# A change to a kernel

A Trainium2 kernel in Tile. Each change is traced through the code before it is run; then its result is given, and at the end why.

## The inputs

From the reference program:

~~~python
D_MODEL = 1024
BATCH = 1
SEQ = 256
DEPTH = 1
CHUNK = 64
GLA_HEADS = 4
GLA_DK = 64
GLA_DV = 128
GLA_GATE_RANK = 16
GLA_TAU = 16.0
ATT_HEADS = 8
ATT_DH = 64
IDX_HEADS = 8
IDX_DH = 32
TOPK_MAX = 256
Q_BLOCK = CHUNK
REL_BUCKETS = 32
REL_MAX_DIST = 128
N_GROUPS = 4
EXPERTS_PER_GROUP = 8
N_EXPERTS = N_GROUPS * EXPERTS_PER_GROUP
EXPERT_TOPK = 2
D_EXPERT = 128
EPS = 1e-6
GLA_QK_W = GLA_HEADS * GLA_DK
GLA_V_W = GLA_HEADS * GLA_DV
ATT_W = ATT_HEADS * ATT_DH
IDX_Q_W = IDX_HEADS * IDX_DH
SPLITS = (GLA_QK_W, GLA_QK_W, GLA_V_W, GLA_V_W, GLA_GATE_RANK, ATT_W, ATT_W, ATT_W, IDX_Q_W, IDX_DH, IDX_HEADS, D_MODEL, D_MODEL)
D_IN = 2 * GLA_QK_W + 2 * GLA_V_W + GLA_GATE_RANK + 3 * ATT_W + IDX_Q_W + IDX_DH + IDX_HEADS + 2 * D_MODEL
HEAD_DIM = 64
N_HEADS_FOX = 8
N_HEADS_DIL = 8
D_FOX = N_HEADS_FOX * HEAD_DIM
D_DIL = N_HEADS_DIL * HEAD_DIM
D_MIX = D_FOX + D_DIL
D_PROJ = 3 * D_FOX + 3 * D_DIL + N_HEADS_FOX
BLOCK = 128
ROPE_THETA = 10000.0
NEG = -1e30
def setup_inputs(seed=0):
    out = dict(first_inputs(seed))
    for name, value in second_inputs(seed + 1).items():
        if name != "x":
            out[name + "_2"] = value
    return out
def setup_inputs(seed=0):
    import zlib
    import numpy as np
    out = dict(_drawn_inputs(seed))
    spreads = {}
    factors = {'g_gla': 3.052,
     'g_q': 8.0,
     'g_k': 4.145,
     'b_re': 8.0,
     'q_norm_fox_2': 4.034,
     'q_norm_dil_2': 3.678,
     'k_norm_dil_2': 3.412,
     'out_norm_fox_2': 10.774,
     'out_norm_dil_2': 11.099,
     'b_router_group_2': 15.439,
     'b_router_expert_2': 27.009,
     'norm_ffn_2': 5.396}
    for name, (base, spread) in spreads.items():
        noise = np.random.default_rng([zlib.crc32(name.encode()), seed]).standard_normal(out[name].shape)
        drawn = base * np.exp(spread * noise) if base else spread * noise
        out[name] = jnp.asarray(drawn.astype(out[name].dtype))
    for name, factor in factors.items():
        out[name] = (out[name] * factor).astype(out[name].dtype)
    return out
~~~

## The kernel

This version passes the check below. Parts that the changes do not touch are left out, as marked.

~~~python
import math
from collections import deque
from contextlib import ExitStack
import ml_dtypes
import numpy as np
import concourse.bass as bass
import concourse.tile as tile
from concourse import mybir
from concourse._compat import with_exitstack
F32 = mybir.dt.float32
F32R = mybir.dt.float32r
BF16 = mybir.dt.bfloat16
# ... lines 13 to 17 left out
P = 128
T = 256
NT = 2
D = 1024
EPS = 1e-6
NEG = -1e30
CAP = 32
# ... lines 25 to 28 left out
WCOLS = 4096
# ... lines 30 to 36 left out
        self.at, self.parts, self.n = {}, [], 0
# ... lines 38 to 42 left out
        self.at[name] = (self.n, a.shape[1])
# ... lines 44 to 49 left out
def t5_bucket(rel):
    half, exact = 16, 8
# ... lines 52 to 61 left out
    def feat(name, shape=(8, P)):
# ... lines 63 to 82 left out
    same = (i[:, None] // 64) == (i[None, :] // 64)
# ... lines 84 to 122 left out
def two_blocks(ctx: ExitStack, tc: tile.TileContext, A: dict, at: dict, out: bass.AP):
    nc = tc.nc
    const = ctx.enter_context(tc.tile_pool(name="const", bufs=1))
    more = ExitStack()
    stream_a = ctx.enter_context(tc.tile_pool(name="stream_a", bufs=1))
    psum = ctx.enter_context(tc.tile_pool(name="psum", bufs=1, space=PSUM))
    slots = deque([(stream_a, N_STREAM)] * N_STREAM)
# ... lines 130 to 132 left out
        for _ in range(n):
            slots.insert(where, (pool, n))
    def keep_stream(where):
        pool = ctx.enter_context(tc.tile_pool(name="stream_k", bufs=1))
# ... lines 137 to 152 left out
    def open_phase(name, level="outer"):
        close_phase(level)
        pools[level] = stacks[level].enter_context(tc.tile_pool(name=name, bufs=1, side="right"))
    def bank(name="ps", bufs=4):
        return psum.tile([P, 512], F32, name=name, tag=name, bufs=bufs)
    def acc():
        return bank("acc", 4)
    def wtile(shape, dt=F32, *, tag, bufs, level=None):
        pool = const if level == "const" else pools[level or "outer"]
        return pool.tile(shape, dt, name=tag, tag=tag, bufs=bufs)
    def t4(shape, dt=F32):
        return wtile(shape, dt, tag="b4", bufs=b4[0], level="mid")
    def t5(shape, dt=F32):
        return wtile(shape, dt, tag="b5", bufs=2, level="misc")
    X = const.tile([P, NT, D], F32, name="X")
    packs = {}
    def load_pack(name, level="const"):
# ... lines 170 to 174 left out
    for tt in range(NT):
# ... lines 176 to 187 left out
    ident = con("ident")
# ... lines 189 to 195 left out
        ps = acc()
        for _ in range(n):
# ... lines 198 to 203 left out
    def wload(src, off, nk, n, step=8):
# ... lines 205 to 212 left out
    def split(v):
# ... lines 214 to 217 left out
        for tag in ("whi", "wlo"):
            t = wtile([P, 512], F32R, tag=tag, bufs=4)[:, :n]
            r.append(t if len(v.shape) == 2 else t.rearrange("p (k n) -> p k n", n=v.shape[2]))
# ... lines 221 to 223 left out
        with tc.high_priority(offset=SPLIT_AHEAD):
            turn[1] = nc.scalar.activation(r[0], v, AF.Copy)
# ... lines 226 to 235 left out
    def tok(tt):
        return slice(tt * P, (tt + 1) * P)
    def gemm_tok(ws, hT, accs, then=None):
        for k in range(8):
# ... lines 240 to 242 left out
            for w, ac in zip(ws, accs):
                wh, wl = split(w[:, k, :])
                products([(ac[tt][:, :w.shape[2]], [h[:, k, tok(tt)] for h in hT], (wh, wl), False, k == 0, k == 7, {})
                          for tt in range(NT)])
    def gemm_feat(w, hT, accs):
        for k in range(8):
            wh, wl = split(w[:, k, :])
            sl = [slice(b * P, (b + 1) * P) for b in range(4)]
            products([(accs[b // 2][:, (b % 2) * T:(b % 2 + 1) * T], (wh[:, sl[b]], wl[:, sl[b]]),
                       [h[:, k, :] for h in hT], True, k == 0 and b % 2 == 0, k == 7, {"skip_group_check": True})
                      for b in range(4)])
    def project(src, c0, ns, hT, then=None, step=8):
        ws = [wload(src, 8 * (c0 + sum(ns[:i])), 8, n, step) for i, n in enumerate(ns)]
        ac = [[acc() for _ in range(NT)] for _ in ns]
        gemm_tok(ws, hT, ac, then)
# ... lines 258 to 264 stand in the diff
        nc.vector.tensor_mul(t, y, y)
        nc.vector.tensor_mul(t, t, v)
        nc.vector.tensor_scalar(t, t, -0.5, 1.5, op0=OP.mult, op1=OP.add)
        nc.vector.tensor_mul(y, y, t)
        return y
    def token_rstd(r):
        ss = wtile([P, 2, NT], tag="ss", bufs=2)
        for c in range(2):
            for tt in range(NT):
                junk = wtile([P, 512], tag="sq", bufs=2, level="const")
                nc.scalar.activation(junk, X[:, tt, c * 512:(c + 1) * 512], AF.Square, accum_out=ss[:, c, tt:tt + 1])
        nc.vector.tensor_add(ss[:, 0], ss[:, 0], ss[:, 1])
        r.append(rsqrt_mean(ss[:, 0], NT, 1.0 / D))
    def to_feat(g):
        hi = wtile([P, 8, T], F32R, tag="aT_hi", bufs=1, level="inner")
        lo = wtile([P, 8, T], F32R, tag="aT_lo", bufs=1, level="inner")
        for kp in range(0, 8, 2):
            ps = bank()
            for tt in range(NT):
                for kk in range(2):
                    nc.tensor.transpose(ps[:, kk * T + tt * P:kk * T + (tt + 1) * P],
                                        X[:, tt, (kp + kk) * P:(kp + kk + 1) * P], ident)
            for kk in range(2):
                k = kp + kk
                s = ps[:, kk * T:(kk + 1) * T]
                nc.scalar.activation(hi[:, k, :], s, AF.Copy, scale=g[:, k:k + 1])
# ... lines 291 to 293 left out
    def scaled(dst, src, s):
        nc.scalar.activation(dst, src, AF.Copy, scale=s)
    def head_norm(ps2, rstd):
        q = t4([P, NT, 512])
        ss = wtile([P, NT, 8], tag="hss", bufs=2)
        for tt in range(NT):
            sq = wtile([P, 512], tag="sq", bufs=2, level="const")
            nc.scalar.activation(sq, ps2[tt], AF.Square, scale=rstd[:, tt:tt + 1])
            nc.vector.reduce_sum(ss[:, tt, :], sq.rearrange("p (h d) -> p h d", h=8), axis=AX.X)
        rs = rsqrt_mean(ss.rearrange("p t h -> p (t h)"), 16, 1.0 / 64)
        for tt in range(NT):
# ... lines 305 to 325 left out
        ps = bank()
# ... lines 327 to 342 left out
    def scores(tt, qT, kT, add_psum, add_sbuf, expo):
# ... lines 344 to 347 left out
        for prs in groups:
# ... lines 349 to 367 left out
            for s, pair in enumerate(prs):
                for r in range(2):
# ... lines 370 to 373 left out
                    done.append((h, prob, r, s))
        return tt, done, sm
    def values(scored, v):
        tt, done, sm = scored
# ... lines 378 to 380 left out
        o = bank()
        for b in range(0, len(todo), 4):
            ps = bank()
            for q, ((h, prob, r, s), kt) in enumerate(todo[b:b + 4]):
                nc.tensor.transpose(ps[:, q * P:(q + 1) * P], prob[:, r, s, tok(kt)], ident)
            pT = wtile([P, 512], tag="pT", bufs=2, level="const")
            if b % 8:
                nc.scalar.activation(pT, ps, AF.Copy)
            else:
                nc.vector.tensor_copy(pT, ps)
            for q, ((h, prob, r, s), kt) in enumerate(todo[b:b + 4]):
                nc.tensor.matmul(o[:, h * 64:(h + 1) * 64], pT[:, q * P:(q + 1) * P],
                                 v[:, kt, h * 64:(h + 1) * 64], start=kt == 0, stop=kt == tt)
        on = wtile([P, 512], tag="on", bufs=2, level="const")
        nc.vector.tensor_mul(on.rearrange("p (h d) -> p h d", h=8), o.rearrange("p (h d) -> p h d", h=8),
                             rc[:, :, None].to_broadcast([P, 8, 64]))
        return on
# ... lines 398 to 401 left out
    class Route:
        def __init__(self, g, wr, fast):
            self.fast = fast
            self.w = wtile([P, 8, 36], tag="wrg", bufs=1)
            nc.sync.dma_start(self.w.rearrange("p k n -> p (k n)"), A[wr])
            self.g = con(g)
            self.ss = wtile([P, 2, NT], tag="rss", bufs=1, level="const")
# ... lines 409 to 416 stand in the diff
                tc.keep_in_program_order(
                    nc.gpsimd.tensor_mul(self.w, self.w, self.g[:, :, None].to_broadcast([P, 8, 36])))
            xs = X[:, tt, c * 512:(c + 1) * 512]
            ps = bank()
            for k in range(4):
                nc.tensor.transpose(ps[:, k * P:(k + 1) * P], xs[:, k * P:(k + 1) * P], ident)
            h = wtile([P, 512], tag="pT", bufs=2, level="const")
            nc.vector.tensor_copy(h, ps)
            junk = wtile([P, 512], tag="sq", bufs=2, level="const")
            nc.scalar.activation(junk, xs, AF.Square, accum_out=self.ss[:, c, tt:tt + 1])
            for k in range(4):
# ... lines 428 to 437 stand in the diff
    r_ = []
    w = wload(w_in, 8 * IDX, 8, IDX_W, 2)
    load_pack("m1", "misc")
    ek = t4([P, A["ek"].shape[1]])
    packs["ek"] = ek
    nc.sync.dma_start(ek, A["ek"])
    load_pack("ck")
    before_b = const.tile([P, P], BF16, name="before_b")
    causal_b = const.tile([P, P], BF16, name="causal_b")
    relT = wtile([P, 512], tag="sq", bufs=2, level="const")
    dram = ctx.enter_context(tc.tile_pool(name="scratch", bufs=1, space=bass.MemoryType.DRAM))
    rel_d = dram.tile([8, 512], F32, name="rel_d")
    relB = wtile([P, 8, T], tag="relB", bufs=1, level="misc")
    a2 = [acc(), acc()]
# ... lines 452 to 454 left out
    ki = wtile([P, NT, 4, 32], tag="ki", bufs=1, level="misc")
    wi = wtile([P, NT, 8], tag="wi", bufs=1, level="misc")
    for tt in range(NT):
# ... lines 458 to 462 left out
    for tt in range(NT):
        ps = bank()
        for j in range(2):
            nc.tensor.transpose(ps[:, j * P:(j + 1) * P], qi[:, tt, j * P:(j + 1) * P], ident)
        nc.tensor.transpose(ps[:, 2 * P:3 * P], ki[:, tt].rearrange("p a d -> p (a d)"), ident)
        nc.scalar.activation(idxT[:, :, tok(tt)], ps[:, :3 * P].rearrange("p (j t) -> p j t", j=3), AF.Copy)
    masks = []
    for tt in range(NT):
        Kn = P * (tt + 1)
        sc = wtile([P, T], tag="score", bufs=2, level="misc")
        bk = [bank() for _ in range(4)]
        for j in range(2):
            for r in range(4):
                nc.tensor.matmul(bk[r][:, j * T:j * T + Kn], idxT[32 * r:32 * r + 32, j, tok(tt)],
# ... lines 477 to 488 left out
        for _ in range(8):
# ... lines 490 to 492 left out
        mk = wtile([P, T], BF16, tag="selmask", bufs=2, level="misc")
# ... lines 494 to 496 left out
    ps = bank()
# ... lines 498 to 509 left out
        ps = bank()
# ... lines 511 to 513 left out
    nc.gpsimd.tensor_copy(before_b, con("before"))
# ... lines 515 to 522 left out
    for tt in range(NT):
        scaled(vb[:, tt, :], a2[tt], rstd[:, tt:tt + 1])
    attT = [t4([P, 4, T], F32R) for _ in range(2)]
    for tt in range(NT):
        on = values(scores(tt, qTd, kTd, add_sel, add_rel, neg_max), vb)
# ... lines 528 to 532 left out
    for tt in range(NT):
# ... lines 534 to 537 left out
    ps = bank()
    for tt in range(NT):
# ... lines 540 to 543 left out
    for tt in range(NT):
        nc.tensor.matmul(zp[:, tt * T:(tt + 1) * T], alrT[:17, tok(tt)], con("wa2")[:17, :], start=True, stop=True)
    la = wtile([P, NT, 256], tag="la", bufs=1, level="misc")
    e = wtile([P, 512], tag="sq", bufs=2, level="const")
# ... lines 548 to 555 left out
    for tt in range(NT):
        nc.tensor.matmul(dp[:, tt * T:(tt + 1) * T], con("after"), la[:, tt, :], start=True, stop=True)
    ed = wtile([P, 512], tag="sq", bufs=2, level="const")
# ... lines 559 to 562 left out
    for tt in range(NT):
# ... lines 564 to 568 left out
        for tt in range(NT):
# ... lines 570 to 574 left out
    ps = bank()
    for pair in range(2):
        for tt in range(NT):
# ... lines 578 to 582 left out
    for tt in range(NT):
        scaled(vg[:, tt, :], a2[tt], rstd[:, tt:tt + 1])
    U = [bank() for _ in range(2)]
    for tt in range(NT):
# ... lines 587 to 604 left out
    for tt in range(NT):
# ... lines 606 to 613 left out
    for r in range(2):
        sq = wtile([P, 512], tag="sq", bufs=2, level="const")
# ... lines 616 to 622 left out
    for tt in range(NT):
        og = wtile([P, 512], tag="on", bufs=2, level="const")
# ... lines 625 to 635 left out
    for tt in range(NT):
        nc.gpsimd.tensor_mul(diag[:, tok(tt)], ident, rstd[:, tt:tt + 1].to_broadcast([P, P]))
    ps = bank()
# ... lines 639 to 661 left out
    route = Route("g_ffn", "wr1", True)
    wo.append(wload(A["w_out"], WCOLS, 8, 512))
    def xh(tt, c):
        return X[:, tt, c * 512:(c + 1) * 512]
    def mixed(b):
        ps = bank()
# ... lines 668 to 672 left out
        mm = wtile([P, 2, T], tag="on", bufs=2, level="const")
# ... lines 674 to 677 left out
        nc.scalar.activation(mh[:, b], m, AF.Copy)
        nc.vector.tensor_sub(ml[:, b], m, mh[:, b].bitcast(F32))
    def out_step(c, b, xo):
        wh, wl = split(wo[c][:, b, :])
        products([(xo[tt], (mh[:, b, tok(tt)], ml[:, b, tok(tt)]), (wh, wl), False, b == 0, b == 7, {})
                  for tt in range(NT)])
    xo = [[acc() for _ in range(NT)] for _ in range(2)]
# ... lines 685 to 687 left out
    route.room()
# ... lines 689 to 691 left out
    for b in range(8):
        out_step(1, b, xo[1])
        if b == 1:
            for tt in range(NT):
                nc.vector.tensor_add(xh(tt, 0), xh(tt, 0), xo[0][tt])
        if b == 3:
            route.part(0, 0)
        if b == 5:
            route.part(1, 0)
    for tt in range(NT):
        nc.vector.tensor_add(xh(tt, 1), xh(tt, 1), xo[1][tt])
        route.part(tt, 1)
    def moe(route, gI, br, wgate, wup, wdown, wlast, F, final, total):
        lp, ss, gI = route.lp, route.ss, con(gI)
        nc.vector.tensor_add(ss[:, 0], ss[:, 0], ss[:, 1])
        rstd = rsqrt_mean(ss[:, 0], NT, 1.0 / D)
# ... lines 708 to 716 stand in the diff
        R = range(NT)
        L, v4, eq, em, mk = (small(n, NT, c) for n, c in (("L", 36), ("v4", 4), ("eq", 4), ("em", 32), ("mk", 32)))
        gm, m4 = (small(n, NT, 1) for n in ("gm", "m4"))
        m8, mr = (small(n, NT, 8) for n in ("m8", "mr"))
        nc.gpsimd.memset(mr, 3e38)
        for tt in R:
            nc.vector.scalar_tensor_tensor(L[:, tt], lp[:, tt * 36:(tt + 1) * 36], rstd[:, tt:tt + 1], con(br),
                                           op0=OP.mult, op1=OP.add)
        nc.vector.reduce_max(gm, L[:, :, :4], axis=AX.X)
        nc.vector.tensor_tensor(eq, L[:, :, :4], gm.to_broadcast([P, NT, 4]), op=OP.is_equal)
        nc.vector.tensor_mul(eq, eq, con("rev4")[:, None, :].to_broadcast([P, NT, 4]))
        nc.vector.reduce_max(m4, eq, axis=AX.X)
        nc.vector.tensor_tensor(v4, eq, m4.to_broadcast([P, NT, 4]), op=OP.is_lt)
        nc.vector.scalar_tensor_tensor(em.rearrange("p t (g e) -> p t g e", g=4),
                                       v4[:, :, :, None].to_broadcast([P, NT, 4, 8]), NEG,
                                       L[:, :, 4:].rearrange("p t (g e) -> p t g e", g=4), op0=OP.mult, op1=OP.add)
        for tt in R:
            nc.vector.max(out=m8[:, tt], in_=em[:, tt])
        nc.vector.tensor_copy(mr[:, :, :2], m8[:, :, :2])
        for tt in R:
            nc.vector.match_replace(out=mk[:, tt], in_to_replace=mr[:, tt], in_values=em[:, tt], imm_value=-3e38)
        nc.vector.tensor_scalar(Ab, mk, -2e38, None, op0=OP.is_lt)
        pp = bank()
# ... lines 740 to 742 left out
        nc.tensor.matmul(pp[:, 32:64], ones_b, Ab[:, 0, :], start=False, stop=True)
        nc.tensor.matmul(pp[:, 64:96], ones_b, Ab[:, 0, :], start=True, stop=False)
        nc.tensor.matmul(pp[:, 64:96], ones_b, Ab[:, 1, :], start=False, stop=True)
        nc.vector.scalar_tensor_tensor(pos, Ab, -4096.0, pp[:, :64].rearrange("p (t e) -> p t e", t=2),
                                       op0=OP.mult, op1=OP.add)
# ... lines 748 to 754 stand in the diff
            return S
        keep_warm(4)
        S0 = select(0)
        n1 = F * 8 // 1024
        n2 = F // 128
        per = 2 * n1 + n2
        pieces = LAST_COLUMNS if n2 == 1 else tuple((r, 1) for r in range(n2))
        def wload_columns(c):
            w, r = stream_tile(), []
            for h, n in pieces:
                v = w[:, h * 1024:(h + n) * 1024]
                nc.sync.dma_start(v, bass.AP(tensor=wlast.tensor, offset=wlast.offset + c * P * WCOLS + h * 1024,
                                             ap=[[WCOLS, P], [1, n * 1024]]))
                r.append(v.rearrange("p (e n) -> p e n", e=4))
            return r
        def chunk(what, g, c):
            if what == 2 and g == 7:
                return wload_columns(c)
            src = (wgate, wup, wdown)[what]
            w = stream_tile()
# ... lines 775 to 780 stand in the diff
            if g < 8:
                order.append((0, g, 0))
            if g:
                order += [(2, g - 1, c) for c in range(n2)]
# ... lines 785 to 787 left out
        def fetch(n):
            while len(ready) < min(n, len(order)):
                if not final and len(ready) == len(order) - N_STREAM - 1:
                    shut_stream()
                ready.append(chunk(*order[len(ready)]))
        def take(*what):
            i = order.index(what)
# ... lines 795 to 801 stand in the diff
            nc.scalar.activation(j4[:, tt], L[:, tt, :4], AF.Exp, bias=ng[:, tt], accum_out=gs[:, tt])
            nc.scalar.activation(j8[:, tt, :2], m8[:, tt, :2], AF.Exp, bias=nm[:, tt], accum_out=den[:, tt])
            nc.scalar.activation(ex[:, tt], em[:, tt], AF.Exp, bias=nm[:, tt])
        tc.keep_in_program_order(nc.scalar.preload_act_table(AF.Silu))
        nc.vector.tensor_mul(f, gs, den)
        nc.vector.reciprocal(f, f)
        for tt in R:
            nc.vector.scalar_tensor_tensor(cw[:, tt, :, 1:], Ab[:, tt].rearrange("p (g e) -> p g e", e=4), f[:, tt],
                                           ex[:, tt].rearrange("p (g e) -> p g e", e=4), op0=OP.mult, op1=OP.mult)
            nc.vector.tensor_copy(cw[:, tt, :, 0], rstd[:, tt:tt + 1].to_broadcast([P, 8]))
        most = small("most_f", 1)
        nc.vector.reduce_max(most, pp[:, 64:96], axis=AX.X)
        most_i = wtile([P, 1], I32, tag="most", bufs=1)
        nc.vector.tensor_copy(most_i, most)
        def overflow():
# ... lines 817 to 850 stand in the diff
                        if n2 > 1:
                            v = v[:, :, :, bass.ds(s, 1)]
# ... lines 853 to 863 stand in the diff
                        nc.vector.scalar_tensor_tensor(hs, hs, ce[:, tt:tt + 1], pg[:, P:2 * P],
                                                       op0=OP.mult, op1=OP.mult)
# ... lines 866 to 894 stand in the diff
            for kk in range(2):
                todo = [(h, tt) for tt in R for h in H]
                for i, (h, tt) in enumerate(todo):
                    nc.tensor.matmul(ps[:, kk * n:(kk + 1) * n], h[:, tt, kp + kk, :],
                                     S[:, tt].rearrange("p e s -> p (e s)"), start=i == 0, stop=i == len(todo) - 1)
            k = kp % (8 // gn)
            nc.vector.tensor_mul(XT[kp * gn // 8][:, k:k + 2, :], ps[:, :2 * n].rearrange("p (k s) -> p k s", k=2),
                                 gI[:, kp:kp + 2, None].to_broadcast([P, 2, n]))
        def scatter(g, S):
            es = slice(4 * (g % gn), 4 * (g % gn) + 4)
            ps = bank()
            for tt in R:
                nc.tensor.transpose(ps[:, tok(tt)], S[:, tt, es].rearrange("p e s -> p (e s)").bitcast(F32), ident)
# ... lines 908 to 914 stand in the diff
            nc.vector.tensor_mul(sc[:, 4:8], ps[:, T + 1:T + 5], con("owner"))
            nc.vector.reduce_sum(sc[:, 1:2], sc[:, 4:8], axis=AX.X)
            nc.vector.tensor_mul(sc[:, 1:2], sc[:, 1:2], sc[:, 0:1])
            return ST, sc
        def combine(g, ST, yp, col, n):
            yh, yl = (wtile([P, 512], F32R, tag=tag, bufs=2, level="const")[:, :n] for tag in ("sq", "on"))
# ... lines 921 to 931 stand in the diff
            hid = wtile([P, n2, P], tag="on", bufs=2, level="const")
            nc.vector.scalar_tensor_tensor(hid.rearrange("s c p -> s p c"),
                                           gu[1][:, :F].rearrange("s (p c) -> s p c", c=n2), sc[:, 1:2],
                                           sg[:, :F].rearrange("s (p c) -> s p c", c=n2), op0=OP.mult, op1=OP.mult)
            return hid
        def turned(hid):
            ps = bank()
            for c in range(n2):
                nc.tensor.transpose(ps[:, c * P:(c + 1) * P], hid[:, c, :], ident)
            t = wtile([P, 4, P], tag="pT", bufs=2, level="const")
            nc.scalar.activation(t[:, :n2].rearrange("p c s -> p (c s)"), ps[:, :F], AF.Copy)
            return t
        def down(g, hT_, ST):
# ... lines 945 to 951 stand in the diff
                    for hf in range(2):
                        for j in range(4):
# ... lines 954 to 975 stand in the diff
                overflow()
# ... lines 977 to 989 stand in the diff
                        k = c * kn + kk
                        if i == 0 and fresh and k % 2 == 0 and k < 6:
                            gather(XT, S, k + 2)
                        for j in range(4):
                            mm = nc.tensor.matmul(gu[i][32 * j:32 * j + 32, :F],
                                             XT[k * gn // 8][:, k % (8 // gn), (g % gn) * P + 32 * j:(g % gn) * P + 32 * j + 32],
                                             w[:, j, kk * F:(kk + 1) * F], start=k == 0, stop=k == 7)
                        if i == 0 and c == 0 and kk == kn // 2 - 1 and last:
                            hT_ = turned(last[0])
                    if i == 0 and c == 0 and last:
                        down(g - 1, hT_, last[1])
# ... lines 1001 to 1006 stand in the diff
        down(7, turned(last[0]), last[1])
        if not final:
            more.close()
    moe(route, "g_ffn_i", "br1", A["w_gate"], A["w_up"], A["w_down"], A["w_last"], 128, False, 9)
# ... lines 1011 to 1017 left out
    w_in2 = A["w_in_2"]
# ... lines 1019 to 1022 left out
    def rope_tables(g):
        C = wtile([P, NT, 64], tag="ropeC", bufs=2, level="inner")
        S = wtile([P, NT, 64], tag="ropeS", bufs=2, level="inner")
        cos, sin = (con(n).rearrange("p (t d) -> p t d", t=2) for n in ("cos", "sin"))
        for hf in range(2):
# ... lines 1028 to 1030 left out
            nc.gpsimd.tensor_mul(S[:, :, hf * 32:hf * 32 + 32], sin, go)
        nc.gpsimd.tensor_scalar_mul(S[:, :, :32], S[:, :, :32], -1.0)
        return C, S
    def rope(q, g):
        C, S = rope_tables(g)
        r = t4([P, NT, 512])
        for tt in range(NT):
# ... lines 1038 to 1040 left out
            for hf in range(2):
                nc.vector.tensor_mul(u[:, :, hf * 32:hf * 32 + 32], qv[:, :, 32 - hf * 32:64 - hf * 32],
                                     S[:, tt, None, hf * 32:hf * 32 + 32].to_broadcast([P, 8, 32]))
# ... lines 1044 to 1059 left out
    for tt in range(NT):
# ... lines 1061 to 1067 left out
        junk = wtile([P, 512], tag="sq", bufs=2, level="const")
        feat_split(on, dst, tt, g)
        nc.scalar.activation(junk, on, AF.Square, accum_out=ss[:, tt:tt + 1])
    for tt in range(NT):
        on = values(scores(tt, qTr, kTr, None, add_dil, neg_max), vd)
# ... lines 1073 to 1100 left out
    def add_fox(o, hs, tt, Kn):
        for s, h in enumerate(hs):
            nc.tensor.matmul(o[:, s, :], sel_b[:96, h, :], cb[:96, :Kn], start=s == 0, stop=False,
                             skip_group_check=True)
        nc.tensor.matmul(o[:, :, Kn - P:Kn], ident_b, causal_b[:, None, :].to_broadcast([P, len(hs), P]),
                         start=False, stop=False, skip_group_check=True)
# ... lines 1107 to 1117 left out
    for tt in range(NT):
        scaled(va[:, tt, :], a2[tt], rstd[:, tt:tt + 1])
    wo2 = [wload(A["w_out_2"], (1 - i) * WCOLS, 4, D) for i in range(2)]
    close_phase("inner")
    route = Route("n_ffn", "wr2", False)
    open_stream(2, 3)
    foxT = [wtile([P, 4, T], F32R, tag="foxT", bufs=2) for _ in range(2)]
    fss = wtile([P, NT], tag="dss", bufs=2)
    def out_part(w, src, tts):
        xo = {(tt, c): acc() for tt in tts for c in range(2)}
        for c in range(2):
            for k in range(4):
                wh, wl = split(w[:, k, c * 512:(c + 1) * 512])
                products([(xo[tt, c], [x[:, k, tok(tt)] for x in src], (wh, wl), False, k == 0, k == 3, {})
                          for tt in tts])
        return xo
    def add_out(xo, rs):
        for (tt, c), a in xo.items():
            nc.vector.scalar_tensor_tensor(xh(tt, c), a, rs[:, tt:tt + 1], xh(tt, c), op0=OP.mult, op1=OP.add)
    on = values(scored[1], va)
    out_branch(on, foxT, fss, 1, con("gof"))
    add_out(out_part(wo2[0], dilT, (0, 1)), rsd)
# ... lines 1140 to 1146 stand in the diff
        xo = out_part(wo2[1], foxT, (tt,))
# ... lines 1148 to 1154 stand in the diff
    at = {n: (k, *v) for k, p in packs.items() for n, v in p.at.items()}
    arrays = {"x": a["x"], **{k: p.array() for k, p in packs.items()}}
    i = np.arange(P)
    sel = ((i[:, None] % 32) == np.arange(8)[None, :]) & (i[:, None] < 96)
    arrays["selrow"] = np.repeat(sel, P, 1).astype(ml_dtypes.bfloat16)
    arrays["wr1"] = router(a["w_rg"], a["w_re"].reshape(D, 32))
    arrays["wr2"] = router(a["w_router_group_2"], a["w_router_expert_2"].reshape(4, D, 8).transpose(1, 0, 2).reshape(D, 32))
    for n, k in (("w_in", 8), ("w_br_gla", 4), ("w_br_att", 4), ("w_out", 8), ("w_in_2", 8)):
        arrays[n] = by_column(a[n][0], k, LOADS[n])
# ... lines 1164 to 1171 stand in the diff
    w = a["w_down_2"][0, 28:].reshape(4, P, 4, 4, 256)
    arrays["w_last_2"] = np.ascontiguousarray(w.transpose(3, 1, 2, 0, 4)).reshape(4, P, WCOLS)
    return arrays, at
def kernel(**inputs):
    import concourse.bacc as _bacc
# ... lines 1177 to 1179 left out
    arrays, at = prepare(inputs)
    nc = _bacc.Bacc("TRN2", target_bir_lowering=False, num_devices=1)
    A = {n: nc.dram_tensor(n, v.shape, _mybir.dt.from_np(v.dtype), kind="ExternalInput").ap()
         for n, v in arrays.items()}
    out = nc.dram_tensor("out", (1, T, D), F32, kind="ExternalOutput").ap()
    with _tile.TileContext(nc) as tc:
        two_blocks(tc, A, at, out)
    r = _run(nc, [arrays], core_ids=[0])
    return r.results[0]["out"]
~~~

## The check

Each version is built for the chip and then run in the instruction-level simulator with its race detector on. The run must end, and the outputs must be finite and agree with the reference within bounds. A version can fail by a data race, a semaphore race, a deadlock, NaN or inf, wrong values, a read of memory that it has not written, or a refusal by the build. The simulator fills memory that was never written with NaN and refuses most reads of bytes that still belong to an earlier tile. Tile gives a tile its slot at its first write; tiles of one tag take their slots in the order in which the code first writes them, while other ready work may be reordered; a deadlock over slots is found when the kernel is built.

## Change 1, to the kernel above

~~~diff
--- before.py
+++ after.py
@@ -258,7 +258,7 @@
         return ac if len(ns) > 1 else ac[0]
     def rsqrt_mean(ss, n, scale):
         v, y, t = (wtile([P, 16], tag=tag, bufs=b, level="const")[:, :n]
-                   for tag, b in (("rs_v", 4), ("rs_y", 10), ("rs_t", 4)))
+                   for tag, b in (("rs_v", 2), ("rs_y", 8), ("rs_t", 2)))
         nc.vector.tensor_scalar(v, ss, scale, EPS, op0=OP.mult, op1=OP.add)
         nc.scalar.activation(y, v, AF.Ln)
         nc.scalar.activation(y, y, AF.Exp, scale=-0.5)
@@ -409,8 +409,7 @@
             self.lp, self.first = None, True
         def room(self):
             pool = more.enter_context(tc.tile_pool(name="routed", bufs=1))
-            names = ("H_hi", "H_lo") if self.fast else ("H",)
-            self.H = [pool.tile([P, NT, 8, P], F32R if self.fast else F32, name=n, tag=n, bufs=1) for n in names]
+            self.H = [pool.tile([P, NT, 8, P], F32R, name=n, tag=n, bufs=1) for n in ("H_hi", "H_lo")]
         def part(self, tt, c):
             if self.lp is None:
                 self.lp = bank()
@@ -428,10 +427,10 @@
                 nc.tensor.matmul(self.lp[:, tt * 36:(tt + 1) * 36], h[:, k * P:(k + 1) * P], self.w[:, 4 * c + k, :],
                                  start=self.first, stop=c == 1 and k == 3, skip_group_check=True)
                 self.first = False
-            xv = xs.rearrange("p (q k) -> p k q", k=8)
-            hs = [t[:, tt, :, c * 64:(c + 1) * 64] for t in self.H]
-            nc.scalar.activation(hs[0], xv, AF.Copy)
             if self.fast:
+                xv = xs.rearrange("p (q k) -> p k q", k=8)
+                hs = [t[:, tt, :, c * 64:(c + 1) * 64] for t in self.H]
+                nc.scalar.activation(hs[0], xv, AF.Copy)
                 nc.gpsimd.tensor_sub(hs[1], xv, hs[0].bitcast(F32))
     w_in = A["w_in"]
     hT = to_feat(con("g_mix"))
@@ -708,9 +707,10 @@
         open_phase("moe")
         if len(slots) < total:
             open_stream(total - len(slots), len(slots))
-        H = route.H
-        def small(name, *shape):
-            return wtile([P, *shape], tag=name, bufs=1)
+        H = route.H if route.fast else [X.rearrange("p t (k c) -> p t k c", k=8)]
+        one = 2 if route.fast else 1
+        def small(name, *shape, of=None):
+            return wtile([P, *shape], tag=of or name, bufs=1)
         cw = wtile([P, NT, 8, 5], tag="cw", bufs=1)
         pos = wtile([P, NT, 32], tag="pos", bufs=1)
         Ab = wtile([P, NT, 32], BF16, tag="Ab", bufs=1)
@@ -748,7 +748,7 @@
         gn = 2 if route.fast else 1
         def select(q):
             n = 4 * gn
-            S = wtile([P, NT, n, CAP], F32R if route.fast else F32, tag="S", bufs=2)
+            S = wtile([P, NT, n, CAP], F32R if route.fast else F32, tag="S", bufs=one)
             for tt in R:
                 nc.vector.tensor_tensor(S[:, tt], pos[:, tt, n * q:n * q + n, None].to_broadcast([P, n, CAP]),
                                         con("iota")[:, None, :].to_broadcast([P, n, CAP]), op=OP.is_equal)
@@ -775,6 +775,8 @@
             nc.sync.dma_start(w, bass.AP(tensor=src.tensor,
                                          offset=src.offset + (g * src.shape[1] + c) * P * WCOLS,
                                          ap=[[WCOLS, P], [1, WCOLS]]))
+            if what == 2 and n2 > 1:
+                return [w[:, c_ * 1024:(c_ + 1) * 1024].rearrange("p (e n) -> p e n", e=4) for c_ in range(n2)]
             return w.rearrange("p (e n) -> p e n", e=4)
         order = []
         for g in range(9):
@@ -795,7 +797,7 @@
             fetch(i + 1)
             return ready[i]
         ng, nm, gs, den, f = (small(n, NT, 1) for n in ("ng", "nm", "gs", "den", "f"))
-        j4, j8, ex = (small(n, NT, c) for n, c in (("j4", 4), ("j8", 8), ("ex", 32)))
+        j4, j8, ex = (small(n, NT, c, of=o) for n, c, o in (("j4", 4, "v4"), ("j8", 8, "mr"), ("ex", 32, "mk")))
         nc.vector.tensor_scalar_mul(ng, gm, -1.0)
         nc.vector.tensor_scalar_mul(nm, m8[:, :, 0:1], -1.0)
         for tt in R:
@@ -817,34 +819,35 @@
             count = nc.values_load(most_i[0:1, 0:1], min_val=0, max_val=T,
                                    skip_runtime_bounds_check_because="at most one slot for each token")
             with tc.If(count > CAP):
-                over = wtile([P, NT, 32], tag="over", bufs=1)
+                over = wtile([P, 512], tag="on", bufs=2, level="const")[:, :64].rearrange("p (t e) -> p t e", t=NT)
                 nc.vector.tensor_scalar(over, pos, float(CAP - 4096) - 0.5, None, op0=OP.is_gt)
                 for tt in R:
                     ov = over[:, tt].rearrange("p (g e) -> p g e", e=4)
                     nc.vector.tensor_mul(ov, ov, cw[:, tt, :, 1:])
                     nc.vector.tensor_scalar_mul(over[:, tt], over[:, tt], rstd[:, tt:tt + 1])
-                XD = [wtile([P, 4, T], tag="XT", bufs=2) for _ in range(2)]
-                for kp in range(0, 8, 2):
-                    ps = bank()
-                    h = H[0][:, :, kp:kp + 2, :]
-                    if len(H) > 1:
-                        h = wtile([P, 512], tag="sq", bufs=2, level="const").rearrange("p (t k c) -> p t k c", t=2, k=2)
-                        nc.vector.tensor_add(h, H[0][:, :, kp:kp + 2, :].bitcast(F32), H[1][:, :, kp:kp + 2, :].bitcast(F32))
-                    for kk in range(2):
-                        for tt in R:
-                            nc.tensor.transpose(ps[:, kk * T + tt * P:kk * T + (tt + 1) * P], h[:, tt, kk], ident)
-                    for kk in range(2):
-                        k = kp + kk
-                        nc.vector.tensor_scalar_mul(XD[k // 4][:, k % 4, :], ps[:, kk * T:(kk + 1) * T], gI[:, k:k + 1])
                 W = [wtile([P, 512], tag=tag, bufs=2, level="const") for tag in ("sq", "sq", "pT", "pT")]
                 hs = wtile([P, 512], tag="on", bufs=2, level="const")[:, :P]
-                hT_ = wtile([P, T], tag="ST", bufs=3)
+                hT_ = wtile([P, T], tag="ST", bufs=1 + one)
                 ce = wtile([P, NT], tag="ce", bufs=1)
                 kn = 1024 // F
                 m = min(kn, 4)
                 def part(w, flat, off, ap):
                     nc.gpsimd.dma_start(w, bass.AP(tensor=flat.tensor, offset=flat.offset + off, ap=ap))
-                def hidden_part(g, j, s):
+                def turned_in(tts, XD):
+                    for kp in range(0, 8, 2):
+                        ps = bank()
+                        h = H[0][:, :, kp:kp + 2, :]
+                        if len(H) > 1:
+                            h = wtile([P, 512], tag="sq", bufs=2, level="const").rearrange("p (t k c) -> p t k c", t=2, k=2)
+                            nc.vector.tensor_add(h, H[0][:, :, kp:kp + 2, :].bitcast(F32),
+                                                 H[1][:, :, kp:kp + 2, :].bitcast(F32))
+                        n = len(tts) * P
+                        for kk in range(2):
+                            for i, tt in enumerate(tts):
+                                nc.tensor.transpose(ps[:, kk * n + i * P:kk * n + (i + 1) * P], h[:, tt, kk], ident)
+                        for kk in range(2):
+                            nc.vector.tensor_scalar_mul(XD(kp + kk), ps[:, kk * n:(kk + 1) * n], gI[:, kp + kk:kp + kk + 1])
+                def hidden_part(g, j, s, tts, XD):
                     for i, src in enumerate((wgate, wup)):
                         v = src[bass.ds(g, 1)].rearrange("g c p (e k s f) -> (g c p) e k s f", e=4, k=kn, f=P)
                         v = v[:, bass.ds(j, 1)]
@@ -853,11 +856,11 @@
                         for k in range(0, 8, m):
                             part(W[2 * i + k // 4][:, k % 4 * P:(k % 4 + m) * P].rearrange("p (k f) -> p k f", k=m),
                                  v, (k // kn) * P * WCOLS + k % kn * F, [[WCOLS, P], [F, m], [1, P]])
-                    for tt in R:
+                    for i, tt in enumerate(tts):
                         pg = bank()
                         for q in range(2):
                             for k in range(8):
-                                nc.tensor.matmul(pg[:, q * P:(q + 1) * P], XD[k // 4][:, k % 4, tok(tt)],
+                                nc.tensor.matmul(pg[:, q * P:(q + 1) * P], XD(k)[:, i * P:(i + 1) * P],
                                                  W[2 * q + k // 4][:, k % 4 * P:(k % 4 + 1) * P],
                                                  start=k == 0, stop=k == 7)
                         nc.scalar.activation(hs, pg[:, :P], AF.Silu, scale=rstd[:, tt:tt + 1])
@@ -866,29 +869,41 @@
                         pt = bank()
                         nc.tensor.transpose(pt[:, :P], hs, ident)
                         nc.vector.tensor_copy(hT_[:, tok(tt)], pt[:, :P])
-                    v = wdown[bass.ds(g, 1)].rearrange("g c (s p) (e n) -> g c s p e n", s=n2, e=4)
-                    v = v[:, :, :, :, bass.ds(j, 1)]
                     if n2 > 1:
-                        v = v[:, :, bass.ds(s, 1)]
-                    for c in range(2):
-                        for r in range(n2):
-                            n = P // n2
-                            part(W[c][r * n:(r + 1) * n], v, r * (n // n2) * WCOLS + c * 512,
-                                 [[WCOLS, n // n2], [P * WCOLS, n2], [1, 512]] if n2 > 1
-                                 else [[WCOLS, P], [1, 512]])
-                    for tt in R:
+                        v = wdown[bass.ds(g, 1)].rearrange("g q (s p) (c e n) -> g q s p c e n", s=n2, c=n2, e=4)
+                        v = v[:, :, bass.ds(s, 1), :, :, bass.ds(j, 1)]
+                        for q in range(4):
+                            part(W[q // 2][:, q % 2 * 256:q % 2 * 256 + 256], v, q * P * WCOLS,
+                                 [[WCOLS, P // n2], [1024, n2], [1, 256]])
+                    else:
+                        v = wdown[bass.ds(g, 1)].rearrange("g c p (e n) -> (g c p) e n", e=4)[:, bass.ds(j, 1)]
                         for c in range(2):
-                            py = bank()
-                            nc.tensor.matmul(py, hT_[:, tok(tt)], W[c], start=True, stop=True)
-                            nc.vector.tensor_add(xh(tt, c), xh(tt, c), py)
-                with tc.For_i(0, 8, 1) as g:
-                    with tc.For_i(0, 4, 1) as j:
-                        nc.vector.tensor_copy(ce, over[:, :, bass.ds(g * 4 + j, 1)].rearrange("p t o -> p (t o)"))
-                        if n2 > 1:
-                            with tc.For_i(0, n2, 1) as s:
-                                hidden_part(g, j, s)
-                        else:
-                            hidden_part(g, j, 0)
+                            part(W[c], v, c * 512, [[WCOLS, P], [1, 512]])
+                    for tt in tts:
+                        for c in range(2):
+                            if final:
+                                nc.tensor.matmul(total_[tt][c], hT_[:, tok(tt)], W[c], start=False, stop=True,
+                                                 skip_group_check=True)
+                            else:
+                                py = bank()
+                                nc.tensor.matmul(py, hT_[:, tok(tt)], W[c], start=True, stop=True)
+                                nc.vector.tensor_add(xh(tt, c), xh(tt, c), py)
+                for tts in ((0, 1),) if route.fast else ((0,), (1,)):
+                    if route.fast:
+                        xd = [wtile([P, 4, T], tag="XT", bufs=2) for _ in range(2)]
+                        XD = lambda k: xd[k // 4][:, k % 4]
+                    else:
+                        xd = wtile([P, 8, P], tag="XT", bufs=1)
+                        XD = lambda k: xd[:, k]
+                    turned_in(tts, XD)
+                    with tc.For_i(0, 8, 1) as g:
+                        with tc.For_i(0, 4, 1) as j:
+                            nc.vector.tensor_copy(ce, over[:, :, bass.ds(g * 4 + j, 1)].rearrange("p t o -> p (t o)"))
+                            if n2 > 1:
+                                with tc.For_i(0, n2, 1) as s:
+                                    hidden_part(g, j, s, tts, XD)
+                            else:
+                                hidden_part(g, j, 0, tts, XD)
         def gather(XT, S, kp):
             ps = bank()
             n = gn * P
@@ -908,7 +923,7 @@
             for tt in R:
                 nc.tensor.matmul(ps[:, T:T + 5], S[:, tt, es].rearrange("p e s -> p (e s)").bitcast(F32),
                                  cw[:, tt, g], start=tt == 0, stop=tt == NT - 1)
-            ST = wtile([P, T], F32R, tag="ST", bufs=3)
+            ST = wtile([P, T], F32R, tag="ST", bufs=1 + one)
             nc.scalar.activation(ST, ps[:, :T], AF.Copy)
             sc = wtile([P, 8], tag="sc", bufs=3)
             nc.vector.tensor_copy(sc[:, 0:1], ps[:, T:T + 1])
@@ -921,11 +936,16 @@
             nc.scalar.activation(yh, yp[:, :n], AF.Copy)
             nc.vector.tensor_sub(yl, yp[:, :n], yh.bitcast(F32))
             for tt in R:
-                ps = bank()
+                if final:
+                    ps = total_[tt][col // 512][:, col % 512:col % 512 + n]
+                else:
+                    ps = bank()[:, :n]
                 for i, y in enumerate((yh, yl)):
-                    nc.tensor.matmul(ps[:, :n], ST[:, tok(tt)], y, start=i == 0, stop=i == 1)
+                    nc.tensor.matmul(ps, ST[:, tok(tt)], y, start=i == 0 and (not final or (g == 0 and col % 512 == 0)),
+                                     stop=i == 1, skip_group_check=final)
                 xs = X[:, tt, col:col + n]
-                nc.vector.tensor_add(xs, xs, ps[:, :n])
+                if not final or g == 7:
+                    nc.vector.tensor_add(xs, xs, ps)
                 if final and g == 7:
                     (nc.scalar if col >= 768 else nc.gpsimd).dma_start(out[0, tok(tt), col:col + n], xs)
         def hidden(gu, sg, sc):
@@ -945,7 +965,15 @@
             def step(yp, j, c, w):
                 js = slice(32 * j, 32 * j + 32)
                 nc.tensor.matmul(yp[js], hT_[:, c, js], w, start=c == 0, stop=c == n2 - 1)
-            if g < 7:
+            if n2 > 1:
+                for q in range(4):
+                    w = take(2, g, q)
+                    yp = room()
+                    for c in range(n2):
+                        for j in range(4):
+                            step(yp[:, :256], j, c, w[c][:, j])
+                    combine(g, ST, yp, q * 256, 256)
+            elif g < 7:
                 yp = [acc() for _ in range(2)]
                 for c in range(n2):
                     w = take(2, g, c)
@@ -954,22 +982,16 @@
                             step(yp[hf], j, c, w[:, j, hf * 512:(hf + 1) * 512])
                 for hf in range(2):
                     combine(g, ST, yp[hf], hf * 512, 512)
-            elif n2 == 1:
+            else:
                 for (h, n), w in zip(pieces, take(2, g, 0)):
                     yp = acc()
                     for j in range(4):
                         step(yp[:, :256 * n], j, 0, w[:, j])
                     combine(g, ST, yp, h * 256, 256 * n)
-            else:
-                for q in range(4):
-                    w = take(2, g, q)
-                    yp = acc()
-                    for c in range(n2):
-                        for j in range(4):
-                            step(yp[:, :256], j, c, w[c][:, j])
-                    combine(g, ST, yp, q * 256, 256)
         kn = 1024 // F
         last = None
+        room = bank if final else acc
+        total_ = [[acc() for _ in range(2)] for _ in R] if final else None
         S_next = S0
         for g in range(8):
             if g == 4:
@@ -977,13 +999,13 @@
             fresh = g % gn == 0
             if fresh:
                 S = S_next
-                XT = [wtile([P, 8 // gn, gn * P], tag="XT", bufs=2) for _ in range(gn)]
+                XT = [wtile([P, 8 // gn, gn * P], tag="XT", bufs=one) for _ in range(gn)]
                 gather(XT, S, 0)
-            if g % gn == gn - 1 and g < 7:
+            if route.fast and g % gn == gn - 1 and g < 7:
                 S_next = select((g + 1) // gn)
             gu = []
             for i in range(2):
-                gu.append(acc())
+                gu.append(room())
                 for c in range(n1):
                     w = take(i, g, c)
                     for kk in range(kn):
@@ -1001,6 +1023,8 @@
                 if i == 0:
                     with tc.issue_after(mm.ins):
                         ST, sc = scatter(g, S)
+                    if not route.fast and g < 7:
+                        S_next = select(g + 1)
                     sg = wtile([P, 512], tag="sq", bufs=2, level="const")
                     nc.scalar.activation(sg[:, :F], gu[0][:, :F], AF.Silu, scale=sc[:, 0:1])
             last = (hidden(gu, sg, sc), ST)
@@ -1140,7 +1164,6 @@
     on = values(scored[0], va)
     out_branch(on, foxT, fss, 0, con("gof"))
     close_phase("mid")
-    route.room()
     open_stream(1, len(slots))
     for tt in (1, 0):
         rsf = rsqrt_mean(fss[:, tt:tt + 1], 1, 1.0 / 512)
@@ -1148,7 +1171,7 @@
         for c in range(2):
             nc.vector.scalar_tensor_tensor(xh(tt, c), xo[tt, c], rsf, xh(tt, c), op0=OP.mult, op1=OP.add)
             route.part(tt, c)
-    moe(route, "n_ffn_i", "br2", A["w_gate_2"], A["w_up_2"], A["w_down_2"], A["w_last_2"], 512, True, 10)
+    moe(route, "n_ffn", "br2", A["w_gate_2"], A["w_up_2"], A["w_down_2"], A["w_last_2"], 512, True, 10)
 def prepare(inputs):
     a = {k: np.ascontiguousarray(v) for k, v in inputs.items()}
     packs = tables(a)
@@ -1164,8 +1187,14 @@
     arrays["w_out_2"] = np.concatenate([by_column(h, 4, (D,)) for h in a["w_out_2"].reshape(2, 512, D)], 1)
     for x in ("", "_2"):
         for n in ("w_gate", "w_up", "w_down"):
-            w = a[n + x].reshape(8, 4, P, -1, 1024)
-            arrays[n + x] = np.ascontiguousarray(w.transpose(0, 3, 2, 1, 4)).reshape(8, -1, P, WCOLS)
+            w = a[n + x]
+            if x and n == "w_down":
+                w = w.reshape(8, 4, P, 4, 4, 256).transpose(0, 4, 2, 3, 1, 5)
+            else:
+                if x:
+                    w = w.reshape(32, 8, P, -1).swapaxes(1, 2)
+                w = w.reshape(8, 4, P, -1, 1024).transpose(0, 3, 2, 1, 4)
+            arrays[n + x] = np.ascontiguousarray(w).reshape(8, -1, P, WCOLS)
     w = a["w_down"][0, 28:].reshape(4, P, D)
     arrays["w_last"] = np.concatenate([w[:, :, h * 256:(h + n) * 256].transpose(1, 0, 2).reshape(P, -1)
                                        for h, n in LAST_COLUMNS], 1)[None]
~~~

### Trace

1. The hunks in the diff's order.
 - `rsqrt_mean`: rings rs_v, rs_y, rs_t go to 2, 8, 2.
 - `Route.room` and `Route.part`: H_hi/H_lo are made only on the fast path; the hs copies move under `if self.fast`.
 - `moe` head: H becomes a view of X in the second block; `one` is 2 or 1; `small` gains `of`.
 - `select`: tag S has `one` slots.
 - `chunk`: for n2 > 1 the down weights are returned as a list of 1024-column pieces.
 - j4, j8, ex take the tags of v4, mr, mk.
 - `overflow`: `over` moves from its own tag to "on" (2 slots, const); `turned_in` and the token loop are new; down weights are re-indexed; with `final` the matmuls go to `total_`.
 - `scatter` and hT_: ST has 1 + `one` slots.
 - `combine`: with `final`, PSUM accumulates in four `total_` banks, and X is added at g == 7.
 - `down`: a n2 > 1 branch over four column quarters.
 - Loop: `room` is bank or acc; XT has `one` slots; `select` is late in the second block.
 - Tail: `route.room()` is gone, "n_ffn" replaces "n_ffn_i", and `prepare` gives new weight layouts.

2. The rs rings. `token_rstd`, `head_norm` and `moe` take rs_y results that live on, while rs_v and rs_t end inside the call. Within one call v and t use one slot each, so 2 suffice. Some consumers of rs_y lie in lines left out, so the bound of 8 cannot be fully counted; nothing printed exceeds it.

3. H in the second block. `X.rearrange("p t (k c) -> p t k c", k=8)` makes block k hold features 128k to 128k+127, and the weights for `x` are reshaped to `(32, 8, P, -1)` with the same k-major split. The scale vector becomes `n_ffn`, read as `gI[:, kp:kp + 2, None]`. Does X change while gathers still read it? X is added only when `g == 7` in `combine`, which follows the loop, and overflow with `final` adds into `total_`. That closes it.

4. PSUM accumulation in `total_`. For g = 0, q = 0, col 0, i = 0 start is true: the bits of the bank are cleared in all written quadrants, then columns 0 to 255 are set. With i = 1 the matmul adds. For q = 1, col 256, start is false and the bits are clear, so it overwrites; i = 1 adds. q = 2 has col 512, `col % 512 == 0`, so the second bank is started. For g = 1 to 7 nothing starts again, so all add. The Trainium skill's PSUM page states exactly this: a matmul without first_mm overwrites where the bit is clear and adds where it is set. Overflow at g = 4 adds after groups 0 to 2. Closed.

5. PSUM slots in the second block. `total_` takes all four "acc" slots; `room = bank` moves gu and yp to "ps", with 4 slots. At a middle trip, gu[0], scatter's ps, gu[1] and yp are live at most in turn; gather's bank is evacuated directly by `tensor_mul`. No fifth holder appears in the printed lines.

6. XT, S and ST at one or two slots in the second block. XT of g+1 is written after the second gu loop of g, which ends the reads of XT g. `select(g + 1)` follows `scatter(g, S)`, and the gathers of g (up to k + 2 = 7) were issued in the i = 0 pass. ST holds g−1 and g, two slots; hT_ of overflow joins ST of g = 3 only, again two. These close.

7. j4, j8, ex. j4 follows v4's last read in em; j8 follows mr's read in `match_replace`; ex follows mk's read in Ab. Each earlier tile is finished without needing the later one. Closed.

8. The "on" ring in `overflow`, first block (fast, n2 = 1). Who holds "on", a tag of 2 slots in const? `hid = wtile([P, n2, P], tag="on", bufs=2, level="const")` is written at the end of each trip by `last = (hidden(gu, sg, sc), ST)`. It is read only in the next trip by `turned(last[0])`, at i == 0, c == 0, kk == kn // 2 - 1. `combine` takes "on" for yl, but `down(g - 1, ...)` comes before `hidden` and yl ends there.
 Run by hand: in trip g = 3, `down(2)` uses and frees yl, then hid(3) takes one slot. Trip g = 4 begins with `if g == 4:` and `overflow()`, directly followed by `fresh = ...`; nothing drains `last`. So hid(3) is live on entry, with one slot free.

9. Inside the If, `over` is first written by `nc.vector.tensor_scalar(over, pos, ...)` and takes that free slot. It is read by `nc.vector.tensor_copy(ce, over[:, :, bass.ds(g * 4 + j, 1)]...)` in all 32 trips of the two For_i loops, so it lives to the end of the If. Then `hs = wtile([P, 512], tag="on", ...)` is first written in `hidden_part` by `nc.scalar.activation(hs, pg[:, :P], AF.Silu, ...)`. Three tiles, hid(3), over and hs, want two slots. Before the change `over` had its own tag, leaving hid(3) and hs, exactly 2.

10. Can hid(3) be released first? Its only readers are the transposes in `turned`, which in code order follow the whole If. Could the scheduler bring them ahead? They write `ps = bank()`, tag "ps", and the If's own banks (`turned_in`, pg, pt, py) are first written earlier in the code under that tag. Tiles of one tag are first written in code order, so `turned`'s bank cannot precede them, and the If is one unit into which outside work cannot be interleaved. hs waits for the release of hid(3); that release waits for work behind the If; the If waits for hs. The cycle does not depend on the run-time count, since slots are assigned when the kernel is built.

11. Remaining places. "sq" and "pT" inside overflow: W takes two of each after the h tiles of `turned_in` end; sg ended in `hidden` of g = 3, and t of `turned` is not yet written. These close. In the second block the same hid, over, hs triple recurs. The down layout `transpose(0, 4, 2, 3, 1, 5)` gives [g][q][p][c][e][256], matching `w[:, c_ * 1024:...]` viewed as e, n. It agrees.

12. The accumulation and layout changes hold. The move of `over` into "on" leaves three overlapping tiles in two slots, with hid(3) released only by later work. That is certain on every schedule and met at build, before any value is computed. The forecast is a deadlock over slots.

Verdict before the run: it deadlocks (chance of passing: 5 in 100).

### Result

The version deadlocked.

~~~text
DeadlockException: Deadlock detected!
Tile on_3163 (needed by I-3162, BassTileConditionalBlock from kernel.py::821) is waiting for a slot of tag 'on' (without tag= or offset=, a tile's tag is its name) of pool 'const' (bufs=2); only 1 of that tag's slots is held (by on_3153), but this control-flow block can't start until as many are free as its body uses.
Tile w_3730 (needed by I-3731, InstDMACopy from kernel.py::775) is waiting for a slot of tag 'w' (without tag= or offset=, a tile's tag is its name) of pool 'stream_k' (bufs=1); all of that tag's slots are held by w_3314.
Tile w_3767 (needed by I-3768, InstDMACopy from kernel.py::775) is waiting for a slot of tag 'w' (without tag= or offset=, a tile's tag is its name) of pool 'stream_a' (bufs=5); all of that tag's slots are held by w_3384, w_3473, w_3513, w_3562, w_3681.
If the tiles on a line above must be live at the same time, raise bufs= for their tag or give some of them another tag.
  line 1214, in kernel: with _tile.TileContext(nc) as tc:
~~~

## Trying a fix

Steps 8 to 10 found it: on_3153 is hid(3), the one slot of 'on' held; on_3163 belongs to the If I-3162, whose `over` and `hs` need both. The two w lines follow. `over` can reuse em's slot: `ex` is the last printed read of em.

~~~diff
--- before.py
+++ after.py
@@ -820,5 +820,5 @@
                                    skip_runtime_bounds_check_because="at most one slot for each token")
             with tc.If(count > CAP):
-                over = wtile([P, 512], tag="on", bufs=2, level="const")[:, :64].rearrange("p (t e) -> p t e", t=NT)
+                over = small("over", NT, 32, of="em")
                 nc.vector.tensor_scalar(over, pos, float(CAP - 4096) - 0.5, None, op0=OP.is_gt)
                 for tt in R:
~~~

The If then needs one slot of "on", for `hs`, beside hid(3): two in all, in both blocks. Tag "em" has one slot of the same shape, and its tile ends before `overflow()`, so no space is added. The risk is a left-out later read of em, or a second fault in the new PSUM accumulation, slot counts or weight layouts that the build stop hid. The printed code shows neither. Chance of passing: 84 in 100.

The patched version passed the check.

The run confirms that one "on" slot fewer in the block's body clears the build, and that the rest of the change passes the check; the patched version was not run on a chip. The patch cures the fault and gives up only the new home of `over` in "on"; `over` now waits for the end of `em`. That `em` has no later reader was taken from the printed lines; the try named left-out lines as a risk.

## Why change 1 failed

The deciding rule comes from the message: the block "can't start until as many are free as its body uses". `over` is read by `nc.vector.tensor_copy(ce, over[:, :, bass.ds(g * 4 + j, 1)]...)` in every (g, j) trip, and `hs` is written in the same body, so the body uses 2; 2 − 1 = 1 is free. Before the change the separate tag "over" protected these lines: `hid` and `hs` came to 1 + 1 = 2.

On a chip. The build stops while the instructions are being ordered, so no program exists and nothing reaches a chip.

The trace in hindsight. Steps 8 to 10 decided it, with the right cause. Step 9 says `over` "takes that free slot"; by the message the block never starts, so neither body tile gets a slot. Step 10's "hs waits for the release of hid(3)" is likewise the block waiting. Step 6's "up to k + 2 = 7" is wrong: `k % 2 == 0 and k < 6` gives k = 4 at most, so the last call has kp = 6. Step 8's "read only in the next trip" misses hid(7), read after the loop by `down(7, turned(last[0]), last[1])`. Step 5's "live at most in turn" is wrong for `gu[0]` and `yp`: `down(g - 1, hT_, last[1])` runs at i == 0 and c == 0, while `gu[0]` is still accumulating, so both hold a slot of "ps" there. Step 2 left the rs_y bound open, and step 5 spoke of printed lines only. The failing build settled neither; the patched version passed with both the rs rings and the PSUM ring as the change set them.

To carry over. When a tile used inside a Tile conditional block moves to a shared tag, count every tile of that tag live across the block's entry that its body does not use, plus as many slots as its body uses, and compare the sum with `bufs`.
